# A change to a kernel

A Trainium2 kernel in raw Bass. Each change is traced through the code before it is run; then its result is given, and at the end why.

## The inputs

From the reference program:

~~~python
D_MODEL = 1024
BATCH = 1
SEQ = 512
DEPTH = 2
HEAD_DIM = 64
GROUP_HEADS = 4
GROUP_WIDTH = GROUP_HEADS * HEAD_DIM
N_GROUPS = 4
MIX_WIDTH = N_GROUPS * GROUP_WIDTH
BLOCK = 128
NEG_INF = -1e30
FOX_H = GROUP_HEADS
FOX_BIAS_INIT = 3.0
MLA_H = GROUP_HEADS
MLA_Q_RANK = D_MODEL // 4
MLA_KV_RANK = D_MODEL // 8
MLA_NOPE = HEAD_DIM
MLA_ROPE = HEAD_DIM // 2
MLA_V = HEAD_DIM
ROPE_THETA = 10000.0
SB_H = GROUP_HEADS
SWA_H = GROUP_HEADS
SWA_KV_H = 2
WINDOW = 128
D_FF = ((8 * D_MODEL + 767) // 768) * 256
ALPHA = (2.0 * DEPTH) ** 0.25
BETA = (8.0 * DEPTH) ** -0.25
SPLIT_SIZES = (
    FOX_H * HEAD_DIM, FOX_H * HEAD_DIM, FOX_H * HEAD_DIM, FOX_H,
    MLA_Q_RANK, MLA_KV_RANK, MLA_ROPE,
    SB_H * HEAD_DIM, SB_H * HEAD_DIM, SB_H * HEAD_DIM,
    SWA_H * HEAD_DIM, SWA_KV_H * HEAD_DIM, SWA_KV_H * HEAD_DIM,
)
IN_WIDTH = sum(SPLIT_SIZES)
MIX_WIDTH_2 = D_MODEL
DA_WIDTH = MIX_WIDTH_2 // 2
SC_WIDTH = MIX_WIDTH_2 // 4
DA_HEAD_DIM = 64
Q_BLOCK = 128
def setup_inputs(seed=0):
    out = dict(first_inputs(seed))
    for name, value in second_inputs(seed + 1).items():
        if name != "x":
            out[name + "_2"] = value
    return out
def setup_inputs(seed=0):
    import zlib
    import numpy as np
    out = dict(_drawn_inputs(seed))
    spreads = {}
    factors = {'fox_b_f': 26.392,
     'mla_g_q': 8.0,
     'mla_g_kv': 4.183,
     'swa_sinks': 3.68,
     'mix_g': 2.832,
     'ffn1_norm_2': 4.28,
     'lam_k1_2': 5.857,
     'lam_k2_2': 8.0,
     'subln_gain_2': 20.45,
     'lru_conv_b_2': 13.626,
     'lru_ba_2': 170.939,
     'lru_bx_2': 64.0,
     'ffn2_norm_2': 6.345,
     'final_norm_2': 21.102,
     'mix_norm_2': 3.077,
     'lru_wa_2': 3.109}
    for name, (base, spread) in spreads.items():
        noise = np.random.default_rng([zlib.crc32(name.encode()), seed]).standard_normal(out[name].shape)
        drawn = base * np.exp(spread * noise) if base else spread * noise
        out[name] = __import__('jax').numpy.asarray(drawn.astype(out[name].dtype))
    for name, factor in factors.items():
        out[name] = (out[name] * factor).astype(out[name].dtype)
    return out
~~~

## The kernel

This version passes the check below. Parts that the changes do not touch are left out, as marked.

~~~python
from contextlib import ExitStack, contextmanager
import math
import numpy as np
import concourse.bass as bass
from concourse import mybir
F32 = mybir.dt.float32
F32R = mybir.dt.float32r
ALU = mybir.AluOpType
ACT = mybir.ActivationFunctionType
AX = mybir.AxisListType
P = 128
D = 1024
S = 512
DEPTH = 2
HD = 64
DC = D // P
TT = S // P
# ... lines 18 to 23 left out
SLOTS = 4
# ... lines 25 to 54 left out
class Signal:
# ... lines 56 to 65 left out
        for key in mine:
# ... lines 67 to 70 left out
    def done(self, key, n=1):
        assert key not in self.events, (self.name, key)
        self.total += n
        self.events[key] = [self.total, {}]
        self.open[-1].append(key)
        self.counts.found[self.name] = self.events
        return self.sem, n
    def number(self, key, rounds=None):
# ... lines 79 to 83 left out
        for name, (each, total) in loops.items():
            value = value + each * (here[name] if name in here else total - 1 if rounds is None else rounds)
        return value
    def after(self, key, rounds=None):
        return self.sem, self.number(key, rounds)
    def before(self, key):
        return self.sem, self.number(key) - self.credit
    def carried(self, first, again):
# ... lines 92 to 94 left out
        (start, _), (later, loops) = known[self.name][first], known[self.name][again]
        name, _, i = self.counts.loops[-1]
        each = loops[name][0]
        assert later == start + each, (self.name, first, again)
# ... lines 99 to 105 left out
def build(nc, t, known):
    counts = Counts(known)
    loop = counts.loop
    with ExitStack() as ctx:
        def sb(name, shape, dt=F32):
            return ctx.enter_context(nc.sbuf_tensor(name, shape, dt))
        def overlay(*entries):
            with ExitStack() as scope:
                return [scope.enter_context(nc.sbuf_tensor(*entry)) for entry in entries]
        counts.signals = []
        def signal(name, credit=0):
            s = Signal(counts, ctx.enter_context(nc.semaphore(name)), name, credit)
            counts.signals.append(s)
            return s
        resid = sb("resid", [P, DC, S])
        raw = sb("raw", [P, SLOTS, UNIT])
        w_hi = sb("w_hi", [P, SLOTS, UNIT], F32R)
        w_lo = sb("w_lo", [P, SLOTS, UNIT], F32R)
        ident = sb("ident", [P, P])
        ident_r = sb("ident_r", [P, P], F32R)
        mask_r = sb("mask_r", [P, P], F32R)
        strict_r = sb("strict_r", [P, P], F32R)
        ones = sb("ones", [P, P])
        zero = sb("zero", [P, 1])
        par1 = sb("par1", [P, N1])
# ... lines 131 to 143 stand in the diff
        h_hi, h_lo = overlay(("h_hi", [P, FC, S], F32R), ("h_lo", [P, FC, S], F32R))
        (qmix, fox_k, fox_v, sb_k, sw_v, swa_k, cq, mla_q, mla_k, mla_v, rope, alibi,
         lat_hi, lat_lo) = overlay(
            ("qmix", [P, DC, S], F32), ("fox_k", [P, 2, S], F32), ("fox_v", [P, TT, 256], F32),
            ("sb_k", [P, 2, S], F32), ("sw_v", [P, TT, 384], F32), ("swa_k", [P, S], F32),
            ("cq", [P, 3, S], F32),
            ("mla_q", [P, 4, S], F32), ("mla_k", [P, 4, S], F32), ("mla_v", [P, TT, 256], F32),
            ("rope", [P, 4, S], F32), ("alibi", [P, 4, 256], F32R),
            ("lat_hi", [P, 3, S], F32R), ("lat_lo", [P, 3, S], F32R))
        (mix2, da_k, da_v, sc_c, sc_x, sc_b, lru_x, lru_g, xr, gate_r, gate_i, lru_a, lru_w, t5_hi, t5_lo) = overlay(
            ("mix2", [P, DC, S], F32), ("da_k", [P, 4, S], F32), ("da_v", [P, TT, S], F32),
# ... lines 155 to 159 left out
        _, mix_hi, mix_lo = overlay(("mix2_again", [P, DC, S], F32), ("mix_hi", [P, DC, S], F32R),
                                    ("mix_lo", [P, DC, S], F32R))
        bucket_of, rel, rel_far, rel_rows, rel_hi, rel_lo, bucket_r, t5_row = overlay(
# ... lines 163 to 165 left out
        sb("place_of_h", [P, 2 * FC * S])
# ... lines 167 to 171 left out
        def as_r(ap):
            return ap.bitcast(F32R)
        raw_in = [signal(f"raw_in{u}") for u in range(SLOTS)]
        const_in = signal("const_in")
        rel_in = signal("rel_in")
        x_in = [signal(f"x_in{c}") for c in range(DC)]
        par_in = signal("par_in")
        t5_out = signal("t5_out")
        out_done = signal("out_done")
        fills = signal("fills")
        hi_split = signal("hi_split")
        w_split = signal("w_split", SLOTS)
        w_used = signal("w_used", SLOTS)
        sums = signal("sums")
        scores_ready = signal("scores_ready")
        turned = signal("turned")
        a_read = signal("a_read", 2)
        s_read = signal("s_read", 4)
        x_hi = signal("x_hi")
        squared = signal("squared")
        rooted = signal("rooted")
        affine = signal("affine")
        gated = signal("gated")
        act_step = signal("act_step")
        v_read = signal("v_read", 2)
        x_lo = signal("x_lo")
        value = signal("value")
        centered = signal("centered")
        scaled = signal("scaled")
        diag_ready = signal("diag_ready")
        row_max = signal("row_max")
        probs_ready = signal("probs_ready")
        added = signal("added")
        product = signal("product")
        dve_step = signal("dve_step")
# ... lines 207 to 221 left out
        def _(pool):
            pool.sem_inc(w_split.sem, SLOTS)
# ... lines 224 to 236 left out
        def _(pe):
# ... lines 238 to 240 left out
            def v_bank(key):
                pe.wait_ge(*v_read.before(key))
                return bank_v[v_read.slot(key, 2)]
# ... lines 244 to 265 left out
            def project_rows(tag, n_units, cols):
                per = DC // n_units
                banks = [a_bank((tag, 0)), v_bank((tag, 1)), a_bank((tag, 2)), v_bank((tag, 3))]
                for n in range(n_units):
                    u = unit((tag, "unit", n))
                    for tile in range(TT):
# ... lines 272 to 276 left out
                        if n == n_units - 1 and tile < TT - 1:
                            mm.then_inc(*sums.done((tag, tile)))
                    mm.then_inc(*w_used.done((tag, "unit", n)))
            def token_sums(key, source, n=0, bank=stat_bank):
                for tile in range(TT):
# ... lines 282 to 284 left out
            def spread(tag, groups=1):
                for g in range(groups):
                    pe.wait_ge(*diag_ready.after((tag, g)))
                    pe.matmul(bank_s[g][:, :], ones[:, :], diag[:, g * TT:(g + 1) * TT, :], start=True, stop=True
# ... lines 289 to 299 left out
            def variance(tag):
                for c in range(0, DC, 2):
                    pe.wait_ge(*added.after((tag, "pair", c)))
                    token_sums((tag, "pair", c), squares[:, c, :], c // 2 * TT)
                spread(tag)
            def down(tag):
                for c in range(DC):
                    key = (tag, "down", c)
                    b = v_bank(key)
# ... lines 309 to 319 left out
            def ffn(tag, split, stats=None):
                for k in range(2):
# ... lines 322 to 324 left out
                    project((tag, "up0", k), v_bank)
                    if stats and k == 0:
                        spread(stats[0])
                with loop(pe, tag, FC // 2 - 1):
                    for k in range(2):
                        project((tag, "gate", k), a_bank)
                        project((tag, "up", k), v_bank)
                down(tag)
            def turn(key, source, n):
                pe.wait_ge(*probs_ready.after(key))
                b = a_bank(key)
# ... lines 336 to 342 stand in the diff
                    if lag <= n < len(items) + lag:
                        turn_item(n - lag)
                    if n > lag and items[n - lag - 1][1] == TT - 1:
                        finish(items[n - lag - 1][0])
                    if extra:
                        extra(n)
            heads = [(h, i) for h in range(4) for i in range(TT)]
            def values(tag, h, v, pt, rows, banded=False):
                pe.wait_ge(*a_read.after((tag, h, TT - 1)))
                b = v_bank((tag, "out", h))
                for j in range(TT):
# ... lines 354 to 357 left out
            def half(n):
                return slice(n * HD, (n + 1) * HD)
            def fox():
                def scores(item):
# ... lines 362 to 365 left out
                    pe.matmul(b[:, 0:n], qmix[r, c, cut], fox_k[r, c, 0:n], start=True, stop=True)
                    pe.matmul(b[:, 0:n], aug_q[:, h, cut], aug_k[:, 0:n], start=False, stop=True, skip_group_check=True)
                    pe.matmul(b[:, i * P:n], ident_r[:, :], mask_r[:, :], start=False, stop=True,
                              skip_group_check=True).then_inc(*scores_ready.done(key))
                pe.wait_ge(*act_step.after("aug"))
                pe.wait_ge(*dve_step.after("aug"))
                attend(heads, scores, lambda n: turn(("fox", *heads[n]), work[:, n % 4, :], heads[n][1] + 1),
                       lambda h: values("fox", h, lambda j, h: fox_v[:, j, half(h)], probs_t, half(h % 2)))
            def group_sums(tag, n):
                if n == 6:
                    early_sums(tag, added.after((tag, "squares")), cq[:, 0, :])
# ... lines 377 to 380 left out
            def mla():
                def scores(item):
                    h, i = item
                    key = ("mla", h, i)
# ... lines 385 to 389 left out
                attend(heads, scores, lambda n: turn(("mla", *heads[n]), work[:, n % 4, :], heads[n][1] + 1),
                       lambda h: values("mla", h, lambda j, h: mla_v[:, j, half(h)], probs_t, half(h % 2)),
                       lambda n: group_sums("fox", n))
            def swa():
                def scores(item):
# ... lines 395 to 400 left out
                    pe.matmul(b[:, 0:n - lo], qmix[r, 6 + h % 2, cut], swa_k[r, lo:n], start=True, stop=True)
                    pe.matmul(b[:, 0:n - lo], ident_r[:, :], alibi[:, h, 256 - (n - lo):256],
                              start=False, stop=True, skip_group_check=True).then_inc(*scores_ready.done(key))
                attend(heads, scores, lambda n: turn(("swa", *heads[n]), work[:, n % 4, :], min(heads[n][1], 1) + 1),
                       lambda h: values("swa", h, lambda j, h: sw_v[:, j, 256 + h // 2 * HD:256 + (h // 2 + 1) * HD], probs_t,
                                        half(h // 2), banded=True),
                       lambda n: group_sums("stick", n))
            def stick():
                def scores(item):
                    h, i = item
                    key = ("stick", h, i)
                    n, r = (i + 1) * P, half(h % 2)
                    b = s_bank(key)
# ... lines 414 to 422 stand in the diff
                    n, cut = (i + 1) * P, slice(i * P, (i + 1) * P)
                    lo = max(i - 1, 0) * P
                    for m in range(2):
                        key = ("diff", h, i, m)
# ... lines 427 to 433 left out
                attend(heads, scores,
                       lambda n: turn(("diff", *heads[n]), probs2[:, n % 4 * 2, :], heads[n][1] + 1),
                       lambda h: values("diff", h, lambda j, h: da_v[:, j, h * P:(h + 1) * P], probs2_t, slice(0, P)),
                       lambda n: head_sums(n))
            pe.sem_inc(w_used.sem, SLOTS)
# ... lines 439 to 441 left out
            for m in range(8):
                b = (v_bank if m % 2 else a_bank)(("t5", m))
# ... lines 444 to 447 left out
            with loop(pe, "layer1", DEPTH):
                project("kr", v_bank, lambda c: x_lo.carried(("in1", c), ("ln2", c)))
# ... lines 450 to 456 left out
                token_sums(("lat", "sum", 2), mla_q[:, 2, :], TT)
                for n in range(2):
                    project(("fk", n), v_bank)
# ... lines 460 to 463 left out
                for n in range(2):
                    project(("sk", n), v_bank)
                for n in range(2):
                    project(("wq", n), a_bank)
                banks = [a_bank(("sv", 0)), v_bank(("sv", 1)), a_bank(("sv", 2)), v_bank(("sv", 3))]
                first = w_used.slot(("sv", "unit", 0), SLOTS)
                assert first + 3 <= SLOTS
                rows_hi, rows_lo = (w[:, first:first + 3, :].rearrange("p s c -> p (s c)") for w in (w_hi, w_lo))
                for n, chunks in enumerate(((0, 1), (2, 3, 4), (5, 6, 7))):
                    pe.wait_ge(w_split.sem, w_used.number(("sv", "unit", 0)) + n)
                    for tile in range(TT):
# ... lines 475 to 479 left out
                        if n == 2 and tile < TT - 1:
                            mm.then_inc(*sums.done(("sv", tile)))
                    if n == 1:
                        mm.then_inc(*w_used.done(("sv", "unit", 0)))
                    if n == 2:
                        mm.then_inc(*w_used.done(("sv", "units"), 2))
# ... lines 486 to 524 left out
            with loop(pe, "layer2", DEPTH):
# ... lines 526 to 544 left out
                pe.wait_ge(*par_in.after("tables2"))
# ... lines 546 to 570 left out
        def _(act):
# ... lines 572 to 581 left out
            def copy_bank(key, ready, out, rows=slice(0, P), n=S, func=ACT.Copy, **kw):
                act.wait_ge(*ready.after(key))
                act.activation(out, a_bank(key)[rows, 0:n], func, **kw).then_inc(*a_read.done(key))
# ... lines 585 to 589 left out
            def early_squares(tag, n, source):
                if n == 4:
                    act.wait_ge(*v_read.after((tag, "out", 3)))
# ... lines 593 to 596 left out
            def keep_sums(key, g):
                act.wait_ge(*sums.after((key, "sum")))
                act.activation(small[:, g * TT:(g + 1) * TT], a_bank(key)[:, 0:TT], ACT.Copy).then_inc(*a_read.done(key))
# ... lines 600 to 622 left out
            def ffn(tag):
                def hidden(k, at, gate, up, h):
# ... lines 625 to 627 left out
                    act.wait_ge(*v_read.after((tag, up, k)))
# ... lines 629 to 655 left out
            def keep_turned(tag, n, pt, blocks):
                h, i = heads[n]
                key = (tag, h, i)
                if i == 0 and h >= 2:
                    act.wait_ge(*sums.after((tag, "out", h - 2)))
                act.wait_ge(*turned.after(key))
                lo = i + 1 - blocks
                act.activation(pt[:, h % 2, lo:i + 1, i * P:(i + 1) * P],
                               a_bank(key)[:, 0:blocks * P].rearrange("p (j q) -> p j q", q=P), ACT.Copy
                               ).then_inc(*a_read.done(key))
            heads = [(h, i) for h in range(4) for i in range(TT)]
            def softmax(tag, width, blocks, before=None, source=None):
                for n in range(len(heads) + 3):
                    if n < len(heads):
                        exp_item((tag, *heads[n]), work[:, n % 4, :], width(heads[n][1]), n)
                    if n >= 3:
                        keep_turned(tag, n - 3, probs_t, blocks(heads[n - 3][1]))
                    if before:
                        early_squares(before, n, source)
            act.sem_inc(a_read.sem, 2)
            act.sem_inc(s_read.sem, 4)
# ... lines 677 to 683 left out
            for m in range(0, 8, 2):
                copy_bank(("t5", m), sums, t5_row[:, m, :], n=T5W)
            act.wait_ge(*a_read.after(("t5", 6)))
            act.wait_ge(*v_read.after(("t5", 7)))
            act.dma_start(t5_dram.rearrange("m q w -> q m w"), t5_row[:, :, :]).then_inc(*t5_out.done("rows", 16))
            for c in range(DC):
                act.wait_ge(*x_in[c].after("x"))
                split_hi("in1", c, resid[:, c, :])
            act.wait_ge(*const_in.after("strict"))
            act.activation(ident_r[:, :], ident[:, :], ACT.Copy).then_inc(*act_step.done("ident_r"))
            act.activation(mask_r[:, :], work[:, 0, 0:P], ACT.Copy).then_inc(*act_step.done("mask_r"))
            act.activation(strict_r[:, :], work[:, 0, P:2 * P], ACT.Copy).then_inc(*act_step.done("strict_r"))
            with loop(act, "layer1", DEPTH) as l:
                act.wait_ge(*t5_out.after("rows"))
                act.dma_start(par1[:, :], t["par1"][l]).then_inc(*par_in.done("par1", 16))
                act.dma_start(rope[:, :, :], t["rope"]).then_inc(*par_in.done("rope", 16))
                act.dma_start(mla_v[:, :, :], t["alibi"]).then_inc(*par_in.done("tables1", 16))
                for n in range(3):
                    copy_bank(("c", n), w_used, cq[:, n, :])
                    act.wait_ge(*a_read.after(("c", n)))
                    square(("lat", n), cq[:, n, :], mla_q[:, n, :])
                for n in range(2):
                    copy_bank(("fq", n), w_used, qmix[:, n, :], scale=HD ** -0.5)
                act.wait_ge(*par_in.after("tables1"))
                act.activation(alibi[:, :, :], mla_v[:, :, :], ACT.Copy).then_inc(*act_step.done("alibi_r"))
# ... lines 709 to 711 left out
                act.activation(f[:, 1, :], f[:, 0, :], ACT.Abs).then_inc(*act_step.done("f_abs"))
                act.wait_ge(*act_step.after("f_abs"))
                act.activation(f[:, 1, :], f[:, 1, :], ACT.Exp, scale=-1.0).then_inc(*act_step.done("f_exp"))
                act.wait_ge(*act_step.after("f_exp"))
                act.activation(f[:, 1, :], f[:, 1, :], ACT.Ln, bias=ones[0:4, 0:1]).then_inc(*act_step.done("f_ln"))
                rows_bank = lambda tag, tile, out, n: copy_bank((tag, tile), sums, out, n=n)
                for tile in (0, 2):
                    rows_bank("fv", tile, fox_v[:, tile, :], 256)
                for n in range(3):
                    act.wait_ge(*value.after(("lat", n)))
# ... lines 722 to 736 stand in the diff
                    k = len(tiles)
                    act.wait_ge(*(sums.after(("uv", n)) if n < 2 else w_used.after("ukv")))
                    act.activation(mla_v[:, tiles[0]:tiles[0] + k, :],
                                   a_bank(("uv", n))[:, 0:k * 256].rearrange("p (t c) -> p t c", t=k),
                                   ACT.Copy).then_inc(*a_read.done(("uv", n)))
                causal = lambda i: (i + 1) * P
                softmax("fox", causal, lambda i: i + 1)
# ... lines 744 to 760 stand in the diff
                act.wait_ge(*a_read.after("stick"))
                early_squares("swa", 4, qmix[:, 6:8, :])
                keep_sums("swa", 3)
                root("mixnorm", 4)
                apply_norm("mixnorm", 4, 2, xn_hi)
                norm_ln("ln1", ("ln1_g", "ln1_b"), True)
                ffn("ffn")
                norm_ln("ln2", ("ln2_g", "ln2_b"), True)
            act.dma_start(par2[:, :], t["par2"][0]).then_inc(*par_in.done("par2", 16))
            act.wait_ge(*par_in.after("par2"))
            act.wait_ge(*x_lo.after(("ln2", DC - 1)))
            gained("first", C2["ffn1"], lambda c: None)
            with loop(act, "layer2", DEPTH) as l:
                ffn_scaled("ffn1", "rms1")
                gained("rms2", C2["mix"], lambda c: act.wait_ge(*v_read.after(("ffn1", "down", c))))
                root("rms2", 1)
                act.dma_start(lru_w[:, :, :], t["lru_w"][l]).then_inc(*par_in.done("lru_w", 16))
                t5 = da_v[:, :, :].rearrange("p t c -> p (t c)").rearrange("p (m k) -> p m k", k=256)
                act.dma_start(t5, t["t5_skewed"]).then_inc(*par_in.done("tables2", 16))
                for n in range(2):
                    copy_bank(("lg", n), w_used, lru_g[:, n, :])
                for n in range(2):
                    copy_bank(("scc", n), w_used, sc_c[:, n, :])
                for n in range(2):
                    act.wait_ge(*value.after(("lg", n)))
                    act.activation(lru_g[:, n, :], lru_g[:, n, :], ACT.Gelu_apprx_tanh).then_inc(*act_step.done(("gelu", n)))
                for n in range(2):
                    copy_bank(("scb", n), w_used, sc_b[:, n, :])
                act.wait_ge(*par_in.after("tables2"))
                act.activation(t5_hi[:, :, :], t5, ACT.Copy).then_inc(*act_step.done("t5_hi"))
                lam = par2[:, C2["lam"]:C2["lam"] + 2]
                act.activation(small[:, 96:98], lam, ACT.Abs).then_inc(*act_step.done("lam_abs"))
                act.wait_ge(*act_step.after("lam_abs"))
                act.activation(small[:, 98:100], small[:, 96:98], ACT.Exp, scale=-1.0).then_inc(*act_step.done("lam_exp"))
                act.wait_ge(*sums.after("lam_sums"))
                act.activation(small[:, 66:68], stat_bank[:, 0:2], ACT.Exp).then_inc(*act_step.done("lam_sums"))
                for n in range(4):
                    copy_bank(("q2", n), w_used, mix2[:, n, :])
                for c in range(2):
                    for name, dest, column in (("r", gate_r, "ba"), ("i", gate_i, "bx")):
                        copy_bank(("gate", name, c), sums, dest[:, c, :], func=ACT.Sigmoid,
                                  bias=par2[:, C2[column] + c:C2[column] + c + 1])
                act.wait_ge(*a_read.after(("gate", "i", 1)))
                act.wait_ge(*dve_step.after("s8"))
                for c in range(2):
                    act.activation(lru_a[:, c, :], gate_r[:, c, :], ACT.Exp, scale=small[:, 104 + c:105 + c]
                                   ).then_inc(*act_step.done(("lru_a", c)))
                    act.activation(gate_r[:, c, :], gate_r[:, c, :], ACT.Tanh, scale=small[:, 102 + c:103 + c]
                                   ).then_inc(*act_step.done(("tanh", c)))
                for c in range(2):
                    act.wait_ge(*dve_step.after(("mult2", c)))
                    act.activation(gate_r[:, c, :], gate_r[:, c, :], ACT.Sqrt).then_inc(*act_step.done(("mult", c)))
                act.wait_ge(*dve_step.after("t5_lo"))
                for tile in (0, 2):
                    copy_bank(("v2", tile), sums, da_v[:, tile, :], scale=small[:, tile:tile + 1])
                for n in range(len(heads) + 3):
# ... lines 817 to 820 left out
                    if n >= 3:
                        keep_turned("diff", n - 3, probs2_t, heads[n - 3][1] + 1)
                    h = n // 4 - 2
                    if h in (0, 1) and n % 4 == 0:
                        act.wait_ge(*v_read.after(("diff", "out", h)))
# ... lines 826 to 828 left out
                for h in (2, 3):
                    act.wait_ge(*v_read.after(("diff", "out", h)))
                    square(("subln", h), mix2[:, h, :], work[:, h, :])
                root("subln", 4)
                apply_norm("subln", 4, 1, mix_hi)
                for c in range(4, DC):
                    act.wait_ge(*dve_step.after(("mix2", c)))
                    split_hi("subln", c, mix2[:, c, :], mix_hi)
                gained("rms3", C2["ffn2"], lambda c: act.wait_ge(*v_read.after(("wout", c))))
                act.wait_ge(*x_lo.after(("rms3", DC - 1)))
                act.dma_start(par2[:, :], t["par2"][l + 1]).then_inc(*par_in.done("par2_next", 16))
                ffn_scaled("ffn2", "rms3")
                act.wait_ge(*par_in.after("par2_next"))
                gained("next", C2["ffn1"], lambda c: act.wait_ge(*v_read.after(("ffn2", "down", c))))
            root("final", 1)
        @block.vector
        def _(dve):
            def v_bank(key):
                return bank_v[v_read.slot(key, 2)]
            def step(ins, key):
# ... lines 849 to 854 left out
            def diagonals(tag, groups, column):
                for g in range(groups):
                    for tile in range(TT):
                        j = g * TT + tile
                        ins = dve.tensor_scalar(diag[:, j, :], ident[:, :], small[:, column + j:column + j + 1],
                                                None, ALU.mult)
                    ins.then_inc(*diag_ready.done((tag, g)))
            def inverse_root(tag, groups, n, eps, source=stat_bank):
                dve.tensor_scalar(small[:, 0:groups * TT], source[:, 0:groups * TT], 1.0 / n, eps,
# ... lines 864 to 867 left out
            def inverse(tag, groups):
                dve.wait_ge(*rooted.after(tag))
                step(dve.reciprocal(small[:, 0:groups * TT], small[:, 16:16 + groups * TT]), (tag, "rstd"))
# ... lines 871 to 894 left out
            def factor(tag):
# ... lines 896 to 898 left out
                step(dve.tensor_copy(scale_by[:, :], bank_s[0][:, :]), (tag, "factor"))
            def gained_lo(tag, column, c):
                dve.wait_ge(*x_hi.after((tag, c)))
                dve.scalar_tensor_tensor(out=xn_lo[:, c, :], in0=resid[:, c, :], scalar=par2[:, column + c:column + c + 1],
# ... lines 903 to 905 left out
            def times_factor(out, signalled, ready, source=None):
                dve.wait_ge(*ready)
                dve.tensor_tensor(out, out if source is None else source, scale_by[:, :], ALU.mult).then_inc(*signalled)
# ... lines 909 to 933 left out
            def ffn(tag):
                def hidden(k, at, gate, up, h):
                    dve.wait_ge(*a_read.after((tag, gate, k)))
                    dve.wait_ge(*w_used.after((tag, up, k)))
                    dve.tensor_tensor(work[:, 2 + k, :], work[:, k, :], v_bank((tag, up, k))[:, :], ALU.mult
                                      ).then_inc(*v_read.done((tag, up, k)))
# ... lines 940 to 949 left out
            def ffn_scaled(tag, stats):
                factor(stats)
                def hidden(k, at, gate, up, h):
# ... lines 953 to 955 left out
                    dve.wait_ge(*v_read.after((tag, up, k)))
# ... lines 957 to 965 left out
            def down(tag, first, second, swap, after_chunk=None):
                for c in range(DC):
# ... lines 968 to 977 left out
                    ins.then_inc(*v_read.done(key))
                    if after_chunk:
                        after_chunk(c)
            def keep(key, ready, out, rows=slice(0, P), n=S):
                dve.wait_ge(*ready.after(key))
                dve.tensor_copy(out, v_bank(key)[rows, 0:n]).then_inc(*v_read.done(key))
# ... lines 984 to 1013 left out
            dve.sem_inc(v_read.sem, 2)
# ... lines 1015 to 1028 left out
            for m in range(1, 8, 2):
                keep(("t5", m), sums, t5_row[:, m, :], n=T5W)
# ... lines 1031 to 1033 left out
            dve.wait_ge(*act_step.after("strict_r"))
            with loop(dve, "layer1", DEPTH):
                dve.wait_ge(*par_in.after("tables1"))
                dve.wait_ge(*w_used.after("kr"))
                b = v_bank("kr")
# ... lines 1039 to 1042 left out
                dve.tensor_tensor(work[64:96, 3, :], b[32:64, :], rope[32:64, 3, :], ALU.mult
                                  ).then_inc(*v_read.done("kr"))
                dve.wait_ge(*v_read.after("kr"))
# ... lines 1046 to 1051 left out
                dve.tensor_scalar(small[:, 0:TT], stat_bank[:, 0:TT], 1.0 / 256, 1e-6, ALU.mult, ALU.add)
                dve.tensor_scalar(small[:, TT:2 * TT], stat_bank[:, TT:2 * TT], 1.0 / P, 1e-6, ALU.mult, ALU.add
                                  ).then_inc(*dve_step.done(("lat", "var")))
                inverse("lat", 2)
                for n in range(2):
                    keep(("fk", n), w_used, fox_k[:, n, :])
# ... lines 1058 to 1062 left out
                dve.wait_ge(*act_step.after("f_ln"))
# ... lines 1064 to 1066 left out
                step(dve.tensor_tensor_scan(work[0:4, 3, :], work[0:4, 0, :], work[0:4, 2, :], 0.0,
                                            ALU.mult, ALU.add), "cum0")
                dve.tensor_copy(cum[0:4, :], work[0:4, 3, :]).then_inc(*dve_step.done("cum"))
                for tile in (1, 3):
                    dve.wait_ge(*(sums.after(("fv", 1)) if tile == 1 else w_used.after(("fv", "unit", 1))))
# ... lines 1072 to 1085 stand in the diff
                step(dve.tensor_tensor(work[0:4, 3, :], cum[0:4, :], work[0:4, 2, :], ALU.subtract), "cum_lo")
                one_hot = ident[0:4, 0:4].unsqueeze(2).to_broadcast([4, 4, S])
                for r, part in ((0, 2), (64, 3)):
                    dve.tensor_scalar(aug_k[r:r + 4, :], cum[0:4, :], 0.0, 1.0, ALU.mult, ALU.add)
# ... lines 1090 to 1095 stand in the diff
                    b = v_bank(key)
                    dve.tensor_scalar(mla_q[0:HD, h, :], b[0:HD, :], 96.0 ** -0.5, None, ALU.mult
                                      ).then_inc(*dve_step.done(("q_plain", h)))
                    dve.tensor_tensor(mla_q[64:96, h, :], b[64:96, :], rope[64:96, 0, :], ALU.mult
                                      ).then_inc(*v_read.done(key))
                dve.wait_ge(*w_used.after("uq"))
                b = v_bank(("uq", 4))
# ... lines 1103 to 1105 left out
                ins.then_inc(*v_read.done(("uq", 4)))
                dve.wait_ge(*v_read.after(("uq", 4)))
                for h in range(4):
                    dve.tensor_tensor(mla_q[64:96, h, :], mla_q[64:96, h, :], work[64:96, h, :], ALU.add
                                      ).then_inc(*dve_step.done(("mla_q", h)))
# ... lines 1111 to 1129 stand in the diff
                softmax("swa", lambda i: min(i + 1, 2) * P + 1, lambda h: (half(h // 2), qmix[half(h // 2), 6 + h % 2, :]),
                        "stick")
                early_add("swa")
                dve.wait_ge(*a_read.after("swa"))
                inverse_root("mixnorm", 4, 256, 1e-6, small)
                apply_norm("mixnorm", 4, 2, lambda c: qmix[:, c, :], lambda c: col(par1, C1, "mix_g", c), xn_hi, xn_lo)
                for c in range(DC):
                    dve.wait_ge(*w_used.after(("wo", c)))
                    dve.scalar_tensor_tensor(out=resid[:, c, :], in0=resid[:, c, :], scalar=ALPHA,
                                             in1=v_bank(("wo", c))[:, :], op0=ALU.mult, op1=ALU.add
                                             ).then_inc(*v_read.done(("wo", c)))
                    sum_chunks("ln1", c, v_read.after(("wo", c)))
                norm_ln("ln1", True)
                ffn("ffn")
                down("ffn", ALPHA, 1.0, False, lambda c: sum_chunks("ln2", c, v_read.after(("ffn", "down", c))))
                norm_ln("ln2", True)
            dve.wait_ge(*par_in.after("par2"))
            for c in range(DC):
                gained_lo("first", C2["ffn1"], c)
            with loop(dve, "layer2", DEPTH):
                ffn_scaled("ffn1", "rms1")
                down("ffn1", 1.0, 0.5, True, lambda c: gained_lo("rms2", C2["mix"], c))
                for m, (q, k) in enumerate((("lq1", "lk1"), ("lq2", "lk2"))):
                    ins = dve.tensor_tensor(small[0:HD, 64 + m:65 + m], par2[0:HD, C2[q]:C2[q] + 1],
                                            par2[0:HD, C2[k]:C2[k] + 1], ALU.mult)
# ... lines 1155 to 1158 left out
                for n in range(2):
                    times_factor(lru_x[:, n, :], v_read.done(("lx", n)), w_used.after(("lx", n)), v_bank(("lx", n))[:, :])
                dve.wait_ge(*v_read.after(("lx", 1)))
                for c in range(2):
                    w = lambda k: par2[:, C2["lru_w"] + 2 * k + c:C2["lru_w"] + 2 * k + c + 1]
                    step(dve.tensor_scalar(xr[:, c, :], lru_x[:, c, :], w(3), col(par2, C2, "lru_b", c),
# ... lines 1165 to 1169 left out
                for n in range(2):
                    key = ("scx", n)
                    times_factor(sc_c[:, n, :], dve_step.done(("scc", n)), a_read.after(("scc", n)))
                    times_factor(sc_x[:, n, :], v_read.done(key), w_used.after(key), v_bank(key)[:, :])
                    dve.wait_ge(*dve_step.after(("scc", n)))
                    dve.wait_ge(*v_read.after(key))
                    step(dve.tensor_tensor(sc_x[:, n, :], sc_c[:, n, :], sc_x[:, n, :], ALU.mult), ("sc", n))
                for c in range(2):
                    w = lambda k: par2[:, C2["sc_w"] + 2 * k + c:C2["sc_w"] + 2 * k + c + 1]
# ... lines 1179 to 1186 left out
                dve.wait_ge(*act_step.after("t5_hi"))
                t5 = da_v[:, :, :].rearrange("p t c -> p (t c)").rearrange("p (m k) -> p m k", k=256)
                dve.tensor_tensor(t5_lo[:, :, :], t5, t5_hi[:, :, :].bitcast(F32), ALU.subtract).then_inc(*dve_step.done("t5_lo"))
                dve.wait_ge(*act_step.after("lam_exp"))
# ... lines 1191 to 1199 left out
                step(dve.tensor_scalar(s, par2[:, C2["lam"]:C2["lam"] + 2], -1.0, 0.0, ALU.mult, ALU.max), "sp6")
# ... lines 1201 to 1203 left out
                dve.wait_ge(*act_step.after("lam_sums"))
                step(dve.tensor_tensor(small[:, 68:69], small[:, 67:68], small[:, 66:67], ALU.subtract), "lam0")
                dve.tensor_scalar(small[:, 126:127], small[:, 68:69], par2[:, N2:N2 + 1], None, ALU.subtract
# ... lines 1207 to 1209 left out
                for n in range(4):
                    dve.wait_ge(*a_read.after(("q2", n)))
                    dve.scalar_tensor_tensor(out=mix2[:, n, :], in0=mix2[:, n, :], scalar=HD ** -0.5, in1=scale_by[:, :],
                                             op0=ALU.mult, op1=ALU.mult).then_inc(*dve_step.done(("q2", n)))
                for n in range(4):
                    times_factor(da_k[:, n, :], v_read.done(("k2", n)), w_used.after(("k2", n)), v_bank(("k2", n))[:, :])
                for c in range(2):
                    dve.wait_ge(*act_step.after(("tanh", c)))
# ... lines 1218 to 1221 left out
                for c in range(2):
                    step(dve.tensor_tensor(xr[:, c, :], xr[:, c, :], gate_i[:, c, :], ALU.mult), ("ix", c))
                    dve.wait_ge(*act_step.after(("mult", c)))
# ... lines 1225 to 1227 left out
                    dve.wait_ge(*act_step.after(("gelu", c)))
                    dve.tensor_tensor(mix2[:, 6 + c, :], lru_x[:, c, :], lru_g[:, c, :], ALU.mult
                                      ).then_inc(*dve_step.done(("mix2", 6 + c)))
                for tile in (1, 3):
                    dve.wait_ge(*(sums.after(("v2", 1)) if tile == 1 else w_used.after(("v2", "unit", 3))))
                    dve.tensor_scalar(da_v[:, tile, :], v_bank(("v2", tile))[:, :], small[:, tile:tile + 1], None, ALU.mult
                                      ).then_inc(*v_read.done(("v2", tile)))
                for n in range(len(heads) + 5):
# ... lines 1236 to 1254 left out
                    if n >= 5 and heads[n - 5][1] == TT - 1:
                        h = heads[n - 5][0]
                        keep(("diff", "out", h), sums, mix2[:, h, :])
                dve.wait_ge(*a_read.after(("subln", 1)))
                dve.wait_ge(*sums.after((("subln", 3), "sum")))
                step(dve.tensor_copy(small[:, 2 * TT:4 * TT], stat_bank[:, 2 * TT:4 * TT]), ("subln", "sums"))
# ... lines 1261 to 1263 left out
                    split_lo("subln", c, mix2[:, c, :], mix_hi, mix_lo)
                for c in range(DC):
                    dve.wait_ge(*w_used.after(("wout", c)))
                    dve.tensor_tensor(resid[:, c, :], resid[:, c, :], v_bank(("wout", c))[:, :], ALU.add
                                      ).then_inc(*v_read.done(("wout", c)))
                    gained_lo("rms3", C2["ffn2"], c)
                ffn_scaled("ffn2", "rms3")
                dve.wait_ge(*par_in.after("par2_next"))
                down("ffn2", 1.0, 0.5, True, lambda c: gained_lo("next", C2["ffn1"], c))
            factor("final")
            for c in range(DC):
                dve.scalar_tensor_tensor(out=resid[:, c, :], in0=resid[:, c, :], scalar=col(par2, C2, "final", c),
                                         in1=scale_by[:, :], op0=ALU.mult, op1=ALU.mult).then_inc(*scaled.done(("final", c)))
    return counts.found
def _cols_unit(w):
    return w.reshape(DC, P, P).transpose(1, 0, 2).reshape(P, UNIT)
# ... lines 1280 to 1293 left out
def _units(a):
# ... lines 1295 to 1297 left out
    for l in range(DEPTH):
        w = a["w_in"][l]
        cut = dict(zip("fq fk fv fg cq ckv kr sq sk sv wq wk wv".split(), np.split(
            w, np.cumsum([256, 256, 256, 4, 256, 128, 32, 256, 256, 256, 256, 128]), axis=1)))
        first = np.zeros((D, P), np.float32)
        first[:, 0:4] = cut["fg"]
        first[:, 32:64] = cut["kr"][:, half_of]
        first[:, 64:96] = cut["kr"]
        wq = cut["wq"].reshape(D, 4, HD)[:, pairs].reshape(D, 256)
        out.append(_cols_unit(first))
# ... lines 1308 to 1311 left out
        out += _proj_units(cut["sq"]) + _proj_units(cut["sk"]) + _proj_units(wq)
        rows = np.concatenate([cut["sv"], cut["wv"]], 1).reshape(DC, P, 384).transpose(1, 0, 2)
        out += list(rows.reshape(P, 3, UNIT).transpose(1, 0, 2)) + _proj_units(cut["wk"])
# ... lines 1315 to 1318 left out
        ukv[:, 0:512] = a["mla_w_ukv"][l].reshape(P, 4, 2, HD).transpose(0, 2, 1, 3).reshape(P, 512)
        out.append(ukv)
        wo = a["w_o"][l].copy()
        wo[768:] = wo[768:].reshape(4, HD, D)[pairs].reshape(256, D)
# ... lines 1323 to 1333 left out
def _parameters(a):
    pairs = [0, 2, 1, 3]
    par1 = np.zeros((DEPTH, P, N1), np.float32)
    par2 = np.zeros((DEPTH + 1, P, N2 + 2), np.float32)
# ... lines 1338 to 1368 left out
    par2[DEPTH] = par2[DEPTH - 1]
    return par1, par2, lru_w
def _tables():
# ... lines 1372 to 1379 left out
    scale = f32(96.0 ** -0.5)
# ... lines 1381 to 1393 left out
def arrays(inputs):
    a = {k: np.asarray(v) for k, v in inputs.items()}
    par1, par2, lru_w = _parameters(a)
# ... lines 1397 to 1399 left out
def program(nc, ins):
    t = {name: nc.dram_tensor(f"in_{name}", a.shape, F32, kind="ExternalInput").ap() for name, a in ins.items()}
    t["out"] = nc.dram_tensor("out_0", (P, DC, S), F32, kind="ExternalOutput").ap()
    rows = nc.dram_tensor("t5_rows", (8, P, T5W), F32, kind="Internal")
# ... lines 1404 to 1419 left out
~~~

## The check

Each version is built for the chip and then run in the instruction-level simulator with its race detector on. The run must end, and the outputs must be finite and agree with the reference within bounds. A version can fail by a data race, a semaphore race, a deadlock, NaN or inf, wrong values, a read of memory that it has not written, or a refusal by the build. The simulator fills memory that was never written with NaN and refuses most reads of bytes that still belong to an earlier tile.

## Change 1, to the kernel above

~~~diff
--- before.py
+++ after.py
@@ -131,13 +131,12 @@
         par2 = sb("par2", [P, N2 + 2])
         small = sb("small", [P, 128])
         cum = sb("cum", [4, S])
-        scale_by = sb("scale_by", [P, S])
-        diag = sb("diag", [P, 4 * TT, P])
+        scale_by, diag = overlay(("scale_by", [P, S], F32), ("diag", [P, 4 * TT, P], F32))
+        aug_k, aug_q = overlay(("aug_k", [P, S], F32R), ("aug_q", [P, 4, S], F32R))
+        sb("place_of_factors", [P, 5 * S])
         work = sb("work", [P, 4, S])
         xn_hi, xn_lo = overlay(("xn_hi", [P, DC, S], F32R), ("xn_lo", [P, DC, S], F32R))
-        probs_t, probs, aug_q, aug_k = overlay(
-            ("probs_t", [P, 2, TT, S], F32), ("probs", [P, 3, S], F32),
-            ("aug_q", [P, 4, S], F32R), ("aug_k", [P, S], F32R))
+        probs_t, probs = overlay(("probs_t", [P, 2, TT, S], F32), ("probs", [P, 4, S], F32))
         probs2_t, probs2 = overlay(("probs2_t", [P, 2, TT, S], F32), ("probs2", [P, 8, S], F32))
         squares, = overlay(("squares", [P, DC, S], F32))
         sb("place_of_xn", [P, 2 * DC * S])
@@ -336,7 +335,8 @@
                 for j in range(n):
                     mm = pe.transpose(b[:, j * P:(j + 1) * P], source[:, j * P:(j + 1) * P], ident[:, :])
                 mm.then_inc(*turned.done(key))
-            def attend(items, scores, turn_item, finish, extra=None, lag=3):
+            def attend(items, scores, turn_item, finish, extra=None):
+                lag = 3
                 for n in range(len(items) + lag + 1):
                     if n < len(items):
                         scores(items[n])
@@ -414,9 +414,9 @@
                     pe.matmul(b[:, 0:n], qmix[r, 4 + h // 2, i * P:n], sb_k[r, h // 2, 0:n], start=True, stop=True)
                     pe.matmul(b[:, i * P:n], ident_r[:, :], strict_r[:, :], start=False, stop=True,
                               skip_group_check=True).then_inc(*scores_ready.done(key))
-                attend(heads, scores, lambda n: turn(("stick", *heads[n]), probs[:, n % 3, :], heads[n][1] + 1),
+                attend(heads, scores, lambda n: turn(("stick", *heads[n]), probs[:, n % 4, :], heads[n][1] + 1),
                        lambda h: values("stick", h, lambda j, h: sw_v[:, j, half(h)], probs_t, half(h % 2)),
-                       lambda n: group_sums("mla", n), 2)
+                       lambda n: group_sums("mla", n))
             def diff():
                 def scores(item):
                     h, i = item
@@ -722,15 +722,15 @@
                     split_hi("lat", n, cq[:, n, :], lat_hi)
                 for n in range(2):
                     copy_bank(("sq", n), w_used, qmix[:, 4 + n, :], scale=HD ** -0.5)
-                for n in range(2):
-                    copy_bank(("wq", n), w_used, qmix[:, 6 + n, :], scale=HD ** -0.5)
-                for tile in (0, 2):
-                    rows_bank("sv", tile, sw_v[:, tile, :], 384)
                 act.wait_ge(*dve_step.after("cum_lo"))
                 for h in range(4):
                     for r, part in ((0, 2), (64, 3)):
                         ins = act.activation(aug_q[r:r + 4, h, :], work[0:4, part, :], ACT.Copy, scale=ident[0:4, h:h + 1])
                 ins.then_inc(*act_step.done("aug"))
+                for n in range(2):
+                    copy_bank(("wq", n), w_used, qmix[:, 6 + n, :], scale=HD ** -0.5)
+                for tile in (0, 2):
+                    rows_bank("sv", tile, sw_v[:, tile, :], 384)
                 for h in range(4):
                     copy_bank(("uk", h), sums, mla_k[0:HD, h, :], rows=slice(0, HD))
                 for n, tiles in enumerate(UV_TILES):
@@ -744,17 +744,17 @@
                 act.wait_ge(*sums.after(("fox", "out", 3)))
                 softmax("mla", causal, lambda i: i + 1, "fox", qmix[:, 0:2, :])
                 act.wait_ge(*sums.after(("mla", "out", 3)))
-                for n in range(len(heads) + 2):
+                for n in range(len(heads) + 3):
                     if n < len(heads):
                         key, w = ("stick", *heads[n]), (heads[n][1] + 1) * P
                         b = bank_s[s_read.slot(key, 4)]
                         act.wait_ge(*scores_ready.after(key))
-                        act.activation(probs[:, n % 3, 0:w], b[:, 0:w], ACT.Sigmoid).then_inc(*act_step.done((*key, "beta")))
+                        act.activation(probs[:, n % 4, 0:w], b[:, 0:w], ACT.Sigmoid).then_inc(*act_step.done((*key, "beta")))
                         if n >= 2:
                             act.wait_ge(*dve_step.after(("stick", *heads[n - 2], "products")))
                         act.activation(work[:, n % 2, 0:w], b[:, 0:w], ACT.Sigmoid, scale=-1.0).then_inc(*s_read.done(key))
-                    if n >= 2:
-                        keep_turned("stick", n - 2, probs_t, heads[n - 2][1] + 1)
+                    if n >= 3:
+                        keep_turned("stick", n - 3, probs_t, heads[n - 3][1] + 1)
                     early_squares("mla", n, qmix[:, 2:4, :])
                 act.wait_ge(*sums.after(("stick", "out", 3)))
                 softmax("swa", lambda i: min(i + 1, 2) * P + 1, lambda i: min(i, 1) + 1, "stick", qmix[:, 4:6, :])
@@ -1072,14 +1072,6 @@
                     dve.tensor_copy(fox_v[:, tile, :], v_bank(("fv", tile))[:, 0:256]).then_inc(*v_read.done(("fv", tile)))
                 for n in range(3):
                     split_lo("lat", n, cq[:, n, :], lat_hi, lat_lo)
-                for n in range(2):
-                    keep(("sk", n), w_used, sb_k[:, n, :])
-                for tile in (1, 3):
-                    dve.wait_ge(*(sums.after(("sv", 1)) if tile == 1 else w_used.after(("sv", "units"))))
-                    dve.tensor_copy(sw_v[:, tile, :], v_bank(("sv", tile))[:, 0:384]).then_inc(*v_read.done(("sv", tile)))
-                keep("wk", w_used, swa_k[:, :])
-                dve.wait_ge(*v_read.after("wk"))
-                dve.sem_inc(*v_read.done("skipped"))
                 dve.tensor_copy(as_r(work[0:4, 2, :]), cum[0:4, :]).then_inc(*dve_step.done("cum_hi"))
                 step(dve.tensor_copy(aug_q[:, :, :], zero[:, 0:1].unsqueeze(2).to_broadcast([P, 4, S])), "aug_zero")
                 step(dve.tensor_copy(aug_k[:, :], zero[:, 0:1].to_broadcast([P, S])), "aug_k0")
@@ -1090,6 +1082,14 @@
                     dve.tensor_scalar(aug_k[r + 32:r + 36, :], work[0:4, part, :], -1.0, None, ALU.mult)
                     ins = dve.tensor_copy(aug_q[r + 32:r + 36, :, :], one_hot)
                 ins.then_inc(*dve_step.done("aug"))
+                for n in range(2):
+                    keep(("sk", n), w_used, sb_k[:, n, :])
+                for tile in (1, 3):
+                    dve.wait_ge(*(sums.after(("sv", 1)) if tile == 1 else w_used.after(("sv", "units"))))
+                    dve.tensor_copy(sw_v[:, tile, :], v_bank(("sv", tile))[:, 0:384]).then_inc(*v_read.done(("sv", tile)))
+                keep("wk", w_used, swa_k[:, :])
+                dve.wait_ge(*v_read.after("wk"))
+                dve.sem_inc(*v_read.done("skipped"))
                 for h in range(4):
                     key = ("uq", h)
                     dve.wait_ge(*sums.after(key))
@@ -1111,19 +1111,19 @@
                 causal = lambda i: (i + 1) * P
                 softmax("fox", causal, lambda h: (half(h % 2), qmix[half(h % 2), h // 2, :]))
                 softmax("mla", causal, lambda h: (half(h % 2), qmix[half(h % 2), 2 + h // 2, :]), "fox")
-                for n in range(1, len(heads) + 4):
+                for n in range(1, len(heads) + 5):
                     if n <= len(heads):
                         h, i = heads[n - 1]
                         key, w, k = ("stick", h, i), (i + 1) * P, (n - 1) % 2
-                        tail, beta = work[:, 2 + k, :], probs[:, (n - 1) % 3, :]
+                        tail, beta = work[:, 2 + k, :], probs[:, (n - 1) % 4, :]
                         dve.wait_ge(*s_read.after(key))
                         step(dve.tensor_tensor_scan(tail[:, 0:w][:, ::-1], work[:, k, 0:w][:, ::-1],
                                                     zero[:, 0:1].to_broadcast([P, w]), 1.0, ALU.mult, ALU.add),
                              (*key, "products"))
                         dve.tensor_tensor(beta[:, 0:w - 1], beta[:, 0:w - 1], tail[:, 1:w], ALU.mult
                                           ).then_inc(*probs_ready.done(key))
-                    if n >= 4 and heads[n - 4][1] == TT - 1:
-                        h = heads[n - 4][0]
+                    if n >= 5 and heads[n - 5][1] == TT - 1:
+                        h = heads[n - 5][0]
                         keep(("stick", "out", h), sums, qmix[half(h % 2), 4 + h // 2, :], half(h % 2))
                     if n == 5:
                         early_add("mla")
~~~

### Trace

1. The hunks in order.
- Allocation: `scale_by` and `diag` become an overlay. `aug_k` and `aug_q` overlay the same start, held by `place_of_factors`. `probs` grows from 3 to 4 slots.
- `attend`: `lag` is fixed at 3.
- PE `stick`: turns from `probs[:, n % 4, :]` with lag 3.
- ACT: the `aug_q` copies move ahead of the `wq` and `sv` copies.
- ACT stick loop: `n % 4`, `len(heads) + 3`, `keep_turned` at `n - 3`.
- DVE: the `sk`, `sv`, `wk` block, with its `v_read.after("wk")` wait, moves behind the aug construction.
- DVE stick loop: `% 4`, output kept at `n - 5`.

2. Does the new placement fit? `scale_by` takes 512*4 = 2048 bytes and `diag` 16*128*4 = 8192, so 10240 together. `aug_k` takes 2048 and `aug_q` 4*512*4 = 8192, also 10240. `place_of_factors` reserves 5*512*4 = 10240. The total equals the old allocation. In the xn place, `probs_t` is 16384 and `probs` 8192, so 24576 of the 32768 reserved. Space is unchanged.

3. Can aug writes hit a live `diag` or `scale_by`? In layer 1 the preceding user is the `lat` norm. DVE writes aug after the three `split_lo("lat", ...)` calls. ACT's `split_hi("lat", n, ...)` follows `value.after(("lat", n))`, so the normalised values exist by then. They are formed from the spread factors, which PE makes by reading `diag`. The exact value lines are left out. By data dependence, the `lat` reads of `diag` precede their results.

4. Can the next `diag` write hit a live aug? PE reads `aug_q` and `aug_k` in fox scores. The next printed norm is `inverse_root("mixnorm", 4, ...)`, after the fox, mla, stick and swa loops and after `a_read.after("swa")`. PE matmuls complete in program order, so every fox score has completed. On the second trip, `aug_zero` and `aug_k0` rewrite all 128 partitions before partial rows are filled, so no diagonal values remain in unused rows. This closes.

5. Why was aug construction late before? It shared the xn place, and projections still read xn. The new place is disjoint from xn. The early writes therefore no longer need the projections finished, and losing the `wk` wait does not expose xn.

6. Does the moved wait protect anything else? `cum[0:4, :]` is written with `dve_step.done("cum")`, and `cum_hi` reads it. Formerly `dve.wait_ge(*v_read.after("wk"))` lay between. Now the printed instructions between are two `fox_v` copies, with waits on PE signals, and three `split_lo` calls. Their body is left out. The Trainium skill's Vector page warns that program order with DRAIN does not make a same-engine read-after-write safe, and that a semaphore or one intervening DVE op removes the measured stale read. Five large DVE operations intervene. Whether `split_lo` or the omitted code supplies a semaphore covering `cum` cannot be shown. This remains the least closed access. The later `cum_lo` read of `work[0:4, 2, :]` lies behind the `aug_zero` and `aug_k0` steps. The overwrite of `work[0:4, 2, :]` by `cum_hi` follows the stepped scan `cum0`.

7. Is ACT ordered with the moved aug writes? It waits `dve_step.after("cum_lo")`, which follows both zero fills and the completion of parts 2 and 3. DVE writes `aug_q[r + 32:r + 36]`, ACT writes `[r:r + 4]`: rows 32-35 and 96-99 against 0-3 and 64-67. These are disjoint. PE waits for both `"aug"` keys. Later DVE `uq` writes use `work[64:96, ...]`, away from the parts in rows 0-3.

8. Can the new order lock? ACT has issued the lat splits and `sq` copies before waiting for `cum_lo`. DVE needs `f_ln`, the fv sums and the lat splits, all earlier on ACT or PE. It does not need `wq` or `sv`. PE waiting in `sk` for a V bank needs old `v_read` events, which DVE has issued before aug. The order of `v_read` increments among sk, sv, wk and skipped is unchanged, and so is the order of `a_read` increments for wq and sv. Event numbers are rebuilt from keys. No cycle appears.

9. Stick slots by hand. Item 0 uses slot 0. At ACT n=3, `keep_turned` handles item 0 and waits for its `turned`. At n=4 slot 0 is overwritten, after that wait. At n=9 slot 1 replaces item 5, kept at n=8. At n=15 slot 3 replaces item 11, kept at n=14. The drain trips 16, 17 and 18 keep items 13, 14 and 15. The fourth slot is sufficient.

10. PE against DVE. PE at n=7 issues scores 7, turns item 4, then finishes head 0. DVE at n=8 handles item 7 and then keeps head 0. Score 7 precedes the finish on PE, and item 4's probabilities are already made. For the last head, PE finishes at n=19 and DVE keeps at n=20, the last value of `range(1, 21)`. No output is missed.

11. Banks and `work` in stick. PE score n reuses the bank of n-4. `s_read` for n-4 comes from ACT without needing later turns. The `work[:, n % 2]` overwrite still waits for products n-2. `keep_turned` still waits for values of head h-2 before reusing that half of `probs_t`.

12. Do extra bank uses keep their order? `group_sums("mla", n)` at n=6 now falls after turn 3 on PE. ACT calls `early_squares("mla", n, ...)` after keeping n-3. This is the lag of the fox and mla loops, so turns and sums are paired on both sides alike. The helper bodies are partly left out. `early_add("mla")` stays at DVE n=5, before PE's n=6 use. DVE reaches n=5 needing score 4 and, through ACT, turns 0 and 1, all of which PE issues before its wait.

13. A pass is the likelier forecast. The certain checks of space, aliases, slot reuse, trip counts and progress close. The riskiest new access is the `cum_hi` read of `cum`. Its support is the intervening fox_v and lat Vector operations; a full semaphore closure rests on omitted lines. If that cover is absent, a same-engine data race would be the first failure.

Verdict before the run: it passes the check (chance of passing: 64 in 100).

### Result

The version failed with a data race.

~~~text
RaceCondition: Single-core race (core 0)
READ(cum) without proper synchronization with prior op WRITE(cum) which is DVE instruction #46, but this READ is only synchronized with DVE instructions through #45.
Prior Instruction I-8772 : DVE TensorCopy wait:S[dve_step]>=R[DVE_tmp_8769] out=[dt.float32@cum_set:[[512, 4], [1, 512]]] in=[dt.float32@work_set+1536:[[2048, 4], [1, 512]]]  update:S[dve_step]++1
Current Instruction I-8795 : DVE TensorCopy out=[dt.float32r@work_set+1024:[[2048, 4], [1, 512]]] in=[dt.float32@cum_set:[[512, 4], [1, 512]]]  update:S[dve_step]++1
~~~

## Trying a fix

Step 6 named this access. WRITE(cum), I-8772 and DVE instruction #46, is the copy that signals `dve_step.done("cum")`; the READ, I-8795, is the `cum_hi` copy. Its coverage stops at #45 since the `v_read.after("wk")` wait moved behind it. A wait for `"cum"` supplies exactly the missing completion.

~~~diff
--- before.py
+++ after.py
@@ -1073,4 +1073,5 @@
                 for n in range(3):
                     split_lo("lat", n, cq[:, n, :], lat_hi, lat_lo)
+                dve.wait_ge(*dve_step.after("cum"))
                 dve.tensor_copy(as_r(work[0:4, 2, :]), cum[0:4, :]).then_inc(*dve_step.done("cum_hi"))
                 step(dve.tensor_copy(aug_q[:, :, :], zero[:, 0:1].unsqueeze(2).to_broadcast([P, 4, S])), "aug_zero")
~~~

The wait names the increment of the `cum` write itself, so the `cum_hi` read and every later Vector read of `cum` follow its completion. That increment is already issued, so no cycle arises, and no event count or space changes. The remaining risk is a race the first one hid, most likely in the shared place of `scale_by`, `diag` and the aug tensors, where some norm lines are left out. The four-slot stick schedule closes by hand, so a pass is likelier. Chance of passing: 78 in 100.

The patched version passed the check.

The run confirms that a wait on the `"cum"` increment removes the reported race and that no second fault lay behind it in this check; the patched version was not run on a chip. The patch cures the fault by ordering the read after its producer. It gives up no part of the change, only the freedom to start `cum_hi` before that copy completes.

## Why change 1 failed

The message decides: on DVE, same-engine order without a wait or an explicit drain does not synchronize a read after a write. Before the change, the `keep("wk", ...)` copy was queued after the `cum` write, so waiting for its increment covered that write too.

The Trainium skill's Vector page reports that one intervening DVE operation removed the stale read. Two `fox_v` copies and three `split_lo` calls intervene, so a chip would likely be unharmed.

The trace in hindsight. Step 6 reached the exact pair and quoted the lost wait, and then leaned on "Five large DVE operations intervene". That is the page's account of measured chip behaviour, while the check runs a race detector that wants a wait. Step 13 repeated this: "Its support is the intervening fox_v and lat Vector operations". The forecast of a pass rested on a cover that no step had found.

The printed code pointed to the race, though the body of `split_lo` is left out, so it could not settle it. The `fv` copies wait on `sums` and `w_used`, and `"cum"` was signalled on `dve_step` with no printed wait for it before the read. Other places where DVE goes on from its own result, such as those after `dve.wait_ge(*v_read.after("kr"))` and `dve.wait_ge(*v_read.after(("uq", 4)))`, wait on DVE's own increment. Step 5 judged the lost `wk` wait for xn alone, and its conclusion about xn stands.

The recounts of space (10240 and 24576 bytes), slots and trips in steps 2, 9 and 10 agree with the code.

To carry over. When a block with a wait on the engine's own later increment is moved, list every earlier read and write of that engine which the wait covered, and find another wait or an explicit drain before each later access that conflicts with one of them. Intervening Vector operations may protect the chip as measured, but they do not satisfy this race detector.
